# Two-layer transformer forward pass with attention mixers and convolved gated feed-forward

A Trainium2 kernel in Tile, and a series of changes to it. Each change is traced through the code, then its result is given.

The kernel runs a forgetting-attention layer and a dilated-attention layer over 1024 tokens, each followed by a gated feed-forward network with a short causal convolution. Matrix operands are split into a rounded F32R part, copied on ScalarE, and a residual, subtracted on VectorE; in the projections, three matmuls per operand pair then accumulate in PSUM. The feed-forward up-projection forms each 2×2 block product with seven products into three PSUM banks, `X`, `Q` and `Z`, while GpSimdE combines weight blocks. Its loop runs `part` three steps, `prep` five steps and `load` six steps ahead of each step's use, and interleaves the first two blocks. Tiles come from tagged pools with fixed slot counts, and tracked reads and writes supply the ordering between engines.

## The inputs

The reference program's inputs, by name, type and shape:

~~~text
x: float32 [1, 1024, 1024]
a_w_in: float32 [1, 1024, 3088]
a_b_f: float32 [1, 16]
a_w_out: float32 [1, 1024, 1024]
b_w_q: float32 [1, 1024, 1536]
b_w_out: float32 [1, 512, 1024]
kv_norm_g: float32 [1024]
w_kv: float32 [1024, 3072]
mix_norm_g: float32 [2, 1024]
ffn_norm_g: float32 [2, 1024]
ffn_w_up: float32 [2, 1024, 5632]
ffn_conv_w: float32 [2, 3, 5632]
ffn_conv_b: float32 [2, 5632]
ffn_w_down: float32 [2, 2816, 1024]
final_norm_g: float32 [1024]
~~~

## The kernel

This version passes the check below. Parts that the changes do not touch are left out, as marked.

~~~python
from contextlib import ExitStack, nullcontext
import concourse.bass as bass
import concourse.tile as tile
from concourse import mybir
from concourse.masks import make_identity
from concourse._compat import with_exitstack
F32 = mybir.dt.float32
F32R = mybir.dt.float32r
I32 = mybir.dt.int32
AF = mybir.ActivationFunctionType
ALU = mybir.AluOpType
PSUM = bass.MemoryType.PSUM
DRAM = bass.MemoryType.DRAM
P = 128
S = 1024
D = 1024
KD = D // P
KH = KD // 2
NB = S // P
H2 = 512
D_FF = 2816
NF = D_FF // P
EPS = 1e-6
BIG = 1.0e30
INIT = 3.0e38
A_HEADS = 16
DILS = (1, 4, 16)
NG = len(DILS)
HPG = 8
CHUNKS = (2,) * 9 + (4,)
RATIO_A = 1.0
RATIO_B = 1.5
def slope(g, h):
    return float(2.0 ** (-8.0 * (g * HPG + h + 1) / (NG * HPG)))
def half(hf):
    return slice(hf * H2, (hf + 1) * H2)
def halves(t):
    return t[:, half(0)], t[:, half(1)]
@with_exitstack
def trunk(ctx, tc, x, a_w_in, a_b_f, a_w_out, b_w_q, b_w_out, kv_norm_g, w_kv,
# ... lines 41 to 45 left out
    def pool(stack, name, bufs=1, **kw):
        return stack.enter_context(tc.tile_pool(name=name, bufs=bufs, reuse_waits="tile", **kw))
# ... lines 48 to 52 left out
    ident = const.tile([P, P], F32, name="ident")
    make_identity(nc, ident)
    ones = const.tile([P, 1], F32, name="ones")
    nc.gpsimd.memset(ones, 1.0)
    x_sp = dram.tile([KD, P, S], F32, name="x_sp")
    o_sp = dram.tile([KD, 2, P, S], F32, name="o_sp")
    conv_sp = dram.tile([P, 4, 2 * NF], F32, name="conv_sp")
    aug = dram.tile([A_HEADS, 2, 4, S], F32, name="aug")
    yh = yp.tile([P, KD, S], F32R, name="yh")
    yl = yp.tile([P, KD, S], F32R, name="yl")
    def load_half(src, nk, cols, gain=None):
        raw, wh, wl = (wp.tile([P, H2], dt, name=n, bufs=b)[:, :nk * cols].rearrange(
# ... lines 65 to 74 left out
    def load_cols(w, c0, cols=P, gain=None):
        v = w.rearrange("(k p) c -> p k c", p=P)
        nk = v.shape[1]
        step = H2 // cols if cols >= P else nk
        res = []
        for k in range(0, nk, step):
            n = min(step, nk - k)
            res += load_half(v[:, k:k + n, c0:c0 + cols], n, cols,
                             None if gain is None else gain[:, k:k + n])
        return res
    def mm3(ps, terms):
        n = len(terms)
        for i, ((ah, al), (bh, bl)) in enumerate(terms):
            nc.tensor.matmul(ps, ah, bh, start=(i == 0), stop=False)
            nc.tensor.matmul(ps, ah, bl, start=False, stop=False)
            nc.tensor.matmul(ps, al, bh, start=False, stop=(i == n - 1))
            yield 3 * ps.shape[1]
    def project(ps, w, hf):
        sl = half(hf)
        yield from mm3(ps, [(w[k], (yh[:, k, sl], yl[:, k, sl])) for k in range(len(w))])
    def stream(tasks):
        w = None
        for i, (load, body) in enumerate(tasks):
            w = w or load()
            ahead = tasks[i + 1][0]() if i + 1 < len(tasks) else None
            yield from body(w)
            w = ahead
    def run(gen):
        for _ in gen:
            pass
    def weave(main, filler, ratio, ready=lambda: True):
        due = 0.0
        done = False
        for c in main:
            due = due + c * ratio if ready() else 0.0
            while due > 0 and not done:
                f = next(filler, None)
                done = f is None
                due -= f or 0
        while not done:
            done = next(filler, None) is None
    def split(h, l, src):
        nc.scalar.copy(h, src)
        return nc.vector.tensor_tensor(out=l, in0=src, in1=h.bitcast(F32), op=ALU.subtract).ins
    def rstd(r, ms, t):
        nc.scalar.activation(r, ms, AF.Sqrt)
        nc.vector.reciprocal(r, r)
        nc.vector.scalar_tensor_tensor(out=t, in0=r, scalar=-0.5, in1=r,
                                       op0=ALU.mult, op1=ALU.mult)
        nc.vector.tensor_tensor(out=t, in0=t, in1=ms, op=ALU.mult)
        nc.vector.scalar_tensor_tensor(out=r, in0=t, scalar=1.5, in1=r,
                                       op0=ALU.add, op1=ALU.mult)
    def mean_sq(ms, ss):
        nc.vector.tensor_scalar(out=ms, in0=ss, scalar1=1.0 / D, scalar2=EPS,
                                op0=ALU.mult, op1=ALU.add)
    def square_sums(fp, xT, hf, ds):
        acc, free = halves(fp.tile([P, S], F32, name="ca" if hf else "cg"))
        sq = [half_tile(fp) for _ in range(2)]
        for d in ds:
            nc.scalar.activation(sq[d % 2] if d else acc, xT[:, d, half(hf)], AF.Square)
            if d:
                nc.vector.tensor_tensor(out=acc, in0=acc, in1=sq[d % 2], op=ALU.add)
        return acc, free
    def token_rstd(fp, ps, xT, hf, sums=None):
        acc, free = sums or square_sums(fp, xT, hf, range(KD))
        for b in range(4):
            ins = nc.tensor.matmul(ps[:, b:b + 1], acc[:, b * P:(b + 1) * P], ones,
                                   start=True, stop=True)
        ms, r, t = (fp.tile([P, 4], F32, name=n, bufs=2) for n in ("nms", "nr", "nt"))
        mean_sq(ms, ps[:, 0:4])
        rstd(r, ms, t)
        return r, free, ins.ins
    def feature_rstd(fp, psum, xT, hf, sums=None):
        rt, r, first = token_rstd(fp, psum(), xT, hf, sums)
        ps = psum()
        for b in range(4):
            ins = nc.tensor.transpose(ps[:, b * P:(b + 1) * P],
                                      rt[:, b:b + 1].to_broadcast([P, P]), ident)
        nc.scalar.copy(r, ps)
        return r, (first, ins.ins)
    def gained(y, xT, gain, ds, sl):
        if gain is None:
            return [xT[:, d, sl] for d in ds]
        for i, d in enumerate(ds):
            nc.scalar.activation(y[i], xT[:, d, sl], AF.Identity, scale=gain[:, d:d + 1])
        return y
    def normed(y, xT, gain, d, sl, r):
        if gain is None:
            nc.vector.tensor_tensor(out=y, in0=xT[:, d, sl], in1=r, op=ALU.mult)
        else:
            nc.vector.scalar_tensor_tensor(out=y, in0=xT[:, d, sl], scalar=gain[:, d:d + 1],
                                           in1=r, op0=ALU.mult, op1=ALU.mult)
    def half_tile(fp):
        return fp.tile([P, H2], F32, name="u", bufs=4)
    def mid_tile(fp, name):
        return fp.tile([P, S], F32R, name=name, bufs=3)
    def norm_half(fp, psum, xT, gain, hf, raw):
        sl = half(hf)
        xg = gained(raw[KH:], xT, gain, range(KH, KD), sl)
        r, _ = feature_rstd(fp, psum, xT, hf)
        for k in range(KH):
            normed(raw[k], xT, gain, k, sl, r)
        for k in range(KH):
            nc.gpsimd.tensor_tensor(out=raw[KH + k], in0=xg[k], in1=r, op=ALU.mult)
        for d in range(KD):
            split(yh[:, d, sl], yl[:, d, sl], raw[d])
    def transposed_pv(ap, ptr, po, v, cells, groups):
        tp = ptr.tile([P, H2], F32, name="tp")
        pt = ap.tile([P, 2, H2], F32R, name="pt", bufs=3)
# ... lines 184 to 205 left out
    def softmax(t, sc_cuts, masks, nm, l, rl):
        for ci, ((sc, a, b), m) in enumerate(zip(sc_cuts, masks)):
            nc.vector.tensor_tensor_reduce(
                out=t[:, a:b], in0=sc, in1=m, scale=1.0,
                scalar=INIT if ci == 0 else nm[ci - 1], op0=ALU.add, op1=ALU.min,
                accum_out=nm[ci])
        n = sc_cuts[-1][2]
        nc.scalar.activation(t[:, :n], t[:, :n], AF.Exp, bias=nm[len(sc_cuts) - 1],
                             scale=-1.0, accum_out=l)
        nc.vector.reciprocal(rl, l)
        nc.gpsimd.tensor_scalar(out=t[:, :n], in0=t[:, :n], scalar1=rl, scalar2=1.0,
                                op0=ALU.mult, op1=ALU.mult)
    def add_parts(dst, po, tmp, view=lambda t: t):
        nc.scalar.copy(tmp, po[64:P])
        nc.vector.tensor_tensor(out=dst, in0=view(po[0:64]), in1=view(tmp), op=ALU.add)
    w_in = a_w_in[0]
    def forget_gate(gp, w):
        z = gp.tile([A_HEADS, S], F32, name="z")
        e = gp.tile([A_HEADS, S], F32, name="e")
        one = gp.tile([A_HEADS, S], F32, name="one")
        nc.gpsimd.memset(one, 1.0)
        for hf in range(2):
            ps = pmm.tile([P, H2], F32, name="mm")
# ... lines 229 to 233 left out
        nc.vector.scalar_tensor_tensor(out=e, in0=z, scalar=0.0, in1=e,
                                       op0=ALU.min, op1=ALU.subtract)
        nc.vector.tensor_tensor_scan(out=z, data0=one, data1=e, initial=0.0,
                                     op0=ALU.mult, op1=ALU.add)
        ch = gp.tile([A_HEADS, S], F32R, name="ch")
        cl = gp.tile([A_HEADS, S], F32R, name="cl")
        split(ch, cl, z)
        nh = gp.tile([A_HEADS, S], F32, name="e")
        nl = gp.tile([A_HEADS, S], F32, name="z")
# ... lines 243 to 248 left out
    def head_tiles_a(hp, u):
        heads = []
        for j in range(2):
            t = [hp.tile([P, S], F32R, name=f"{n}{j}") for n in ("s1", "s2", "m1", "m2")]
            nc.sync.dma_start(t[1][64:68].bitcast(F32), aug[2 * u + j, 0])
            nc.sync.dma_start(t[3][64:68].bitcast(F32), aug[2 * u + j, 1])
            heads.append(t)
        return heads
    def project_q_a(heads, w):
        for hf in range(2):
            sl = half(hf)
            ps = pmm.tile([P, H2], F32, name="mm")
            yield from project(ps, w, hf)
            for j, (s1, s2, m1, m2) in enumerate(heads):
                pj = ps[64 * j:64 * j + 64]
                nc.scalar.activation(s1[0:64, sl], pj, AF.Copy, scale=-0.125)
                nc.vector.scalar_tensor_tensor(out=s1[64:P, sl], in0=pj, scalar=-0.125,
                                               in1=s1[0:64, sl].bitcast(F32),
                                               op0=ALU.mult, op1=ALU.subtract)
                nc.vector.tensor_copy(s2[0:64, sl], s1[0:64, sl])
    def project_k_a(heads, w):
        for hf in range(2):
            sl = half(hf)
            ps = pmm.tile([P, H2], F32, name="mm")
            yield from project(ps, w, hf)
            for j, (s1, s2, m1, m2) in enumerate(heads):
                pj = ps[64 * j:64 * j + 64]
                split(m1[0:64, sl], m2[0:64, sl], pj)
                nc.vector.tensor_copy(m1[64:P, sl], m1[0:64, sl])
    def project_v_a(vs, hf, w):
        for b in range(4):
            ps = pmm.tile([P, H2], F32, name="mm")
            sl = slice((4 * hf + b) * P, (4 * hf + b + 1) * P)
            yield from mm3(ps[:, :2 * P],
                           [((yh[:, k, sl], yl[:, k, sl]), w[k]) for k in range(KD)])
            for i in range(2):
                src = ps[:, i * P:(i + 1) * P].rearrange("p (j d) -> p j d", j=2)
                split(vs[i][:, b, :, 0:64], vs[i][:, b, :, 64:P], src)
    def scores_a(ap, psc, head, qg):
        s1, s2, m1, m2 = head
        probs = []
        for i in (2 * qg, 2 * qg + 1):
            n = (i + 1) * P
            qs = slice(i * P, n)
            if n > H2 or i == 2 * qg:
                t = ap.tile([P, S], F32, name="t", bufs=4)
            else:
                t = t[:, H2:]
            nm = ap.tile([P, 4], F32, name="nm", bufs=6)
# ... lines 298 to 300 left out
            for c0, c1 in cuts:
                sc = psc.tile([P, H2], F32, name="sc")
                w = max(c1 - c0, 2 * P)
                nc.tensor.matmul(sc[:, :w], s1[:, qs], m1[:, c0:c0 + w], start=True, stop=False)
                nc.tensor.matmul(sc[:, :w], s2[:68, qs], m2[:68, c0:c0 + w],
                                 start=False, stop=True)
                scs.append((sc[:, :c1 - c0], c0, c1))
                yield 2 * w
# ... lines 309 to 313 left out
    def attend_a(ap, ps_, u, heads, v, last):
        psc, ptr, pov = ps_
        def values(qg, j, probs, o):
            po = pov.tile([P, H2], F32, name="po")
# ... lines 318 to 326 left out
            tmp = ap.tile([P, 2 * P], F32, name="otmp", bufs=1)
# ... lines 328 to 331 left out
        for qg in range(4):
            o = ap.tile([P, 2 * P], F32, name="o", bufs=2)
# ... lines 334 to 340 left out
    QW = NG * HPG * 64
    def by_residue(g, hf):
        d = DILS[g]
        n = S // d
        if d == 1:
            return (lambda t: t), (lambda t: t[:, half(hf)])
        return (lambda t: t.rearrange("p (t r) -> p r t", r=d),
                lambda t: t.rearrange("p (r t) -> p r t", r=d)[:, :, hf * (n // 2):
                                                               (hf + 1) * (n // 2)])
    def in_order(g, t, m):
        d = DILS[g]
        if d == 1:
            return t[:, half(m)]
        return t.rearrange("p (t r) -> p r t", r=d)[:, m * d // 2:(m + 1) * d // 2, :]
    def residues(g):
        d = DILS[g]
        return lambda t: t if d == 1 else t.rearrange("p (r t) -> p r t", r=d // 2)
    def project_v_b(vT, v, g, ptr, w, banks):
        for hf in range(2):
            src, dst = by_residue(g, hf)
            ps = banks(hf)
            yield from project(ps, w, hf)
            nc.scalar.copy(dst(vT), src(ps))
            yield 0
        for b4 in range(2):
            tp = ptr.tile([P, H2], F32, name="tp")
            for b in range(4):
                nc.tensor.transpose(tp[:, b * P:(b + 1) * P],
                                    vT[:, (4 * b4 + b) * P:(4 * b4 + b + 1) * P], ident)
            dst = v[:, 4 * b4:4 * b4 + 4]
            split(dst[:, :, :, 0:64], dst[:, :, :, 64:P],
                  tp.rearrange("p (b j d) -> p b j d", b=4, j=2))
    def project_q_b(heads, g, w, banks):
        for hf in range(2):
            src, dst = by_residue(g, hf)
            ps = banks(hf)
            yield from project(ps, w, hf)
            for j, (s1, m1, m2) in enumerate(heads):
                pj = src(ps[64 * j:64 * j + 64])
                nc.scalar.activation(dst(s1[0:64]), pj, AF.Copy, scale=-0.125)
                nc.vector.scalar_tensor_tensor(out=dst(s1[64:P]), in0=pj, scalar=-0.125,
                                               in1=dst(s1[0:64]).bitcast(F32),
                                               op0=ALU.mult, op1=ALU.subtract)
            yield 0
    def project_k_b(heads, g, w, banks):
        for hf in range(2):
            src, dst = by_residue(g, hf)
            ps = banks(hf)
            yield from project(ps, w, hf)
            for j, (s1, m1, m2) in enumerate(heads):
                split(dst(m1[0:64]), dst(m2[0:64]), src(ps[64 * j:64 * j + 64]))
            yield 0
        for s1, m1, m2 in heads:
            nc.vector.tensor_copy(m1[64:P], m1[0:64])
            nc.vector.tensor_copy(m2[64:P], m2[0:64])
    def scores_b(ap, psc, p, g, j, head, nm, ls, m):
        s1, m1, m2 = head
        bias = ap.tile([P, 2 * P], F32, name="bias", bufs=2)
        nc.gpsimd.tensor_scalar(out=bias[:, :P] if g == 2 else bias,
                                in0=dist2 if g == 2 else dist, scalar1=float(DILS[g]),
                                scalar2=slope(g, 2 * p + j), op0=ALU.mult, op1=ALU.mult)
        rl = ap.tile([P, 4], F32, name="rl", bufs=2)
        cell = {}
        for b in range(4 * m, 4 * m + 4):
# ... lines 405 to 407 left out
            sc = psc.tile([P, H2], F32, name="sc")
            qs = slice(b * P, (b + 1) * P)
            ks = slice(ws * P, (ws + 2) * P)
            nc.tensor.matmul(sc[:, :2 * P], s1[:, qs], m1[:, ks], start=True, stop=False)
            nc.tensor.matmul(sc[:, :2 * P], s1[:, qs], m2[:, ks], start=False, stop=True)
            c0 = (lo - ws) * P
            t = ap.tile([P, 2 * P], F32, name="t", bufs=8)
# ... lines 415 to 422 left out
    def attend_b(ap, ps_, p, g, heads, v, og, nm, ls, each_half):
        psc, ptr, pov = ps_
        def values(m, j, cell):
            js = slice(64 * j, 64 * j + 64)
            po = pov.tile([P, H2], F32, name="po")
# ... lines 428 to 439 left out
            tmp = ap.tile([P, H2], F32, name="otmp", bufs=1)
# ... lines 441 to 451 left out
    def merge_b(ap, psc, ls, os, hf):
        sl = half(hf)
        lt = []
        for g in range(NG):
            tp = psc.tile([P, H2], F32, name="sc")
# ... lines 457 to 459 left out
            for i, b in enumerate(blocks):
                if i % 4 == 0:
                    lx = ap.tile([P, 4, 2, 64], F32, name="lx", bufs=2)
# ... lines 463 to 467 left out
                if g == 0:
                    nc.tensor.transpose(tp[:, i * P:(i + 1) * P], lb, ident)
                elif g == 1:
                    nc.tensor.transpose(tpr[:, i], lb, ident)
                else:
                    for r in range(2):
                        nc.tensor.matmul(tpr[:, 2 * b + r], lb,
                                         ident[:, 64 * r + 32 * hf:64 * r + 32 * hf + 32],
                                         start=True, stop=True)
            lt.append(tp)
        mx = ap.tile([P, 4, 2, 64], F32, name="lx", bufs=2).rearrange("p b j d -> p (b j d)")
        e = [ap.tile([P, H2], F32, name=f"e{g}") for g in range(NG)]
# ... lines 480 to 482 left out
        for g in range(NG):
            nc.vector.tensor_tensor(out=e[g], in0=lt[g], in1=mx, op=ALU.subtract)
            nc.scalar.activation(e[g], e[g], AF.Exp)
        nc.gpsimd.tensor_tensor(out=mx, in0=e[0], in1=e[1], op=ALU.add)
        nc.gpsimd.tensor_tensor(out=mx, in0=mx, in1=e[2], op=ALU.add)
        for i in range(4):
            c = slice(i * P, (i + 1) * P)
            nc.vector.reciprocal(mx[:, c], mx[:, c])
        for g in range(NG):
            eng = nc.gpsimd if g == 0 else nc.vector
            eng.tensor_tensor(out=e[g], in0=os[g][:, sl], in1=e[g], op=ALU.mult)
        nc.vector.tensor_tensor(out=e[1], in0=e[1], in1=e[2], op=ALU.add)
        nc.vector.tensor_tensor(out=e[0], in0=e[0], in1=e[1], op=ALU.add)
        nc.vector.tensor_tensor(out=e[0], in0=e[0], in1=mx, op=ALU.mult)
        return e[0]
    placed = []
    def emit_o(ap, k, c, o, last):
        sl = slice(c * 2 * P, (c + 1) * 2 * P)
        if last:
            split(yh[:, k, sl], yl[:, k, sl], o)
            placed.append((k, c))
            return
        parts = [ap.tile([P, 2 * P], F32R, name=n) for n in ("oh", "ol")]
        split(*parts, o)
        for i, t in enumerate(parts):
            nc.sync.dma_start(o_sp[k, i][:, sl], t.bitcast(F32))
    def reload(xT, n):
        for hf in range(2):
            sl = half(hf)
            for k in range(n):
                nc.sync.dma_start(yh[:, k, sl].bitcast(F32), o_sp[k, 0][:, sl])
                nc.sync.dma_start(yl[:, k, sl].bitcast(F32), o_sp[k, 1][:, sl])
            for d in range(KD):
                nc.sync.dma_start(xT[:, d, sl], x_sp[d][:, sl])
    def blocks_done(gen):
        d = 0
        for n in gen:
            if n == 0:
                yield d
                d += 1
    def out_proj(w_out, hf, xT):
        def body(d, w):
            ps = pmm.tile([P, H2], F32, name="mm")
            yield from project(ps, w, hf)
            nc.vector.tensor_tensor(out=xT[:, d, half(hf)], in0=ps, in1=xT[:, d, half(hf)],
                                    op=ALU.add)
            yield 0
        return stream([(lambda d=d: load_cols(w_out, d * P), lambda w, d=d: body(d, w))
                       for d in range(KD)])
    def sides(y3):
        lo, hi, t0, t1 = slice(0, KH), slice(KH, KD), half(0), half(1)
        res = {n: (yh[:, k, t], yl[:, k, t])
               for n, k, t in (("B11", lo, t0), ("T1", lo, t1), ("B21", hi, t0), ("B22", hi, t1))}
        for n in ("T2", "T3", "T4"):
            res[n] = tuple(y3.tile([P, KH, H2], F32R, name=n + p) for p in "hl")
        return res
    def first_half(fp, psum, xT, gain, B, raw):
        norm_half(fp, psum, xT, gain, 0, raw)
        for k in range(KH):
            nc.gpsimd.tensor_tensor(out=raw[KH + k], in0=raw[KH + k], in1=raw[k],
                                    op=ALU.subtract)
            for n, src in (("T2", raw[k]), ("T4", raw[KH + k])):
                nc.sync.dma_start(B[n][1][:, k].bitcast(F32), src)
    def second_half(fp, psum, xT, gain, B, raw, sums):
        sl = half(1)
        b11, diff = (B[n][1].bitcast(F32) for n in ("T2", "T4"))
        b12, b22 = raw[:KH], gained(raw[KH:], xT, gain, range(KH, KD), sl)
        r, steps = feature_rstd(fp, psum, xT, 1, sums)
        def part(n, k, src):
            return split(B[n][0][:, k], B[n][1][:, k], src)
        for k in range(KH):
            normed(b12[k], xT, gain, k, sl, r)
        for k in range(KH):
            t1 = half_tile(fp)
            nc.vector.tensor_tensor(out=t1, in0=b12[k], in1=b11[:, k], op=ALU.subtract)
            part("T1", k, t1)
        t3 = b12
        for k in range(KH):
            with tc.issue_after(done) if k else nullcontext():
                nc.gpsimd.tensor_tensor(out=b22[k], in0=b22[k], in1=r, op=ALU.mult)
            done = nc.gpsimd.tensor_tensor(out=t3[k], in0=b22[k], in1=b12[k],
                                           op=ALU.subtract).ins
        for k in range(KH):
            t2 = half_tile(fp)
            nc.vector.tensor_tensor(out=t2, in0=t3[k], in1=b11[:, k], op=ALU.add)
            last = part("T2", k, t2)
        with tc.issue_after(last):
            for k in range(KH):
                part("T3", k, t3[k])
        with tc.issue_after(done):
            for k in range(KH):
                t4 = half_tile(fp)
                nc.gpsimd.tensor_tensor(out=t4, in0=diff[:, k], in1=t3[k], op=ALU.subtract)
                with tc.issue_after(last):
                    part("T4", k, t4)
        with tc.issue_after(last):
            for k in range(KH):
                part("B22", k, b22[k])
        return steps
    LOAD, PREP, SPLIT = 6, 5, 3
    def ffn(l, xT, fp, psu, y3, B, norm):
# ... lines 584 to 587 left out
        def blocks(t):
            return t.rearrange("p (k c) -> p k c", c=P)
        def tap(c, fb, hf):
            u = half_tile(fp)
            a = hf * H2
            nc.scalar.activation(u, c[:, half(hf)], AF.Identity, bias=cw[:, 3, fb:fb + 1],
                                 scale=cw[:, 2, fb:fb + 1])
            for i in (1, 2):
                t = max(a, i)
                nc.vector.scalar_tensor_tensor(out=u[:, t - a:], in0=c[:, t - i:a + H2 - i],
                                               scalar=cw[:, 2 - i, fb:fb + 1], in1=u[:, t - a:],
                                               op0=ALU.mult, op1=ALU.add)
            return u
        def hl():
            return [wp.tile([P, H2], F32R, name=n, bufs=6) for n in ("wh", "wl")]
        def up(f):
            raw, w, t, ps = {}, {}, {}, {}
            pairs = {}
            def load(*names):
                for n in names:
                    block, half_ = n[1], int(n[2]) - 1
                    if f != 1:
                        raw[n] = (wp.tile([P, H2], F32, name="wraw", bufs=3) if block == "1" else
                                  fp.tile([P, H2], F32, name="fraw", bufs=2))
                    else:
                        if block not in pairs:
                            pairs[block] = mid_tile(fp, "mh" if block == "1" else "ml")
                        raw[n] = halves(pairs[block].bitcast(F32))[half_]
                    fb = f if block == "1" else NF + f
                    nc.sync.dma_start(blocks(raw[n]), wu[:, half_ * KH:half_ * KH + KH,
                                                         fb * P:(fb + 1) * P])
            def prep(n):
                w[n] = hl()
                def combine(dst, a, b, op):
                    nc.gpsimd.tensor_tensor(out=raw[dst], in0=raw[a], in1=raw[b], op=op)
                if n == "S1":
                    raw[n] = fp.tile([P, H2], F32, name="sraw", bufs=2)
                    combine(n, "A21", "A22", ALU.add)
                elif n == "S4":
                    raw[n] = raw["A12"]
                    combine(n, "A12", "A11", ALU.add)
                    combine(n, n, "S1", ALU.subtract)
                elif n == "S2":
                    raw[n] = raw["S1"]
                    combine(n, "S1", "A11", ALU.subtract)
                elif n == "S3":
                    raw[n] = raw["A21"]
                    combine(n, "A11", "A21", ALU.subtract)
            def part(n):
                split(*w[n], raw[n])
            def product(n, bn, bank, start):
                if start:
                    ps[bank] = psu.tile([P, H2], F32, name="up")
                (ah, al), (bh, bl) = w[n], B[bn]
                for k in range(KH):
                    c = slice(k * P, (k + 1) * P)
                    for i, (a, b) in enumerate(((ah, bh), (ah, bl), (al, bh))):
                        nc.tensor.matmul(ps[bank], a[:, c], b[:, k],
                                         start=(start and k == 0 and i == 0),
                                         stop=(k == KH - 1 and i == 2),
                                         skip_group_check=True)
            def tile_of(n):
                if n not in t:
                    t[n] = fp.tile([P, S], F32, name=n)
                return halves(t[n])
            def snap(n, hf, bank):
                nc.scalar.copy(tile_of(n)[hf], ps[bank])
            def add(n, hf, bank, n1, hf1):
                nc.vector.tensor_tensor(out=tile_of(n)[hf], in0=ps[bank], in1=tile_of(n1)[hf1],
                                        op=ALU.add)
            def gate(hf):
                t["gate", hf] = u = tap(t["cg"], NF + f, hf)
                nc.scalar.activation(u, u, AF.Silu)
            def middle(hf):
                if f not in mids:
                    if f < NF - 1:
                        mids[f] = [mid_tile(fp, n) for n in ("mh", "ml")]
                    else:
                        m = y3.tile([P, KH, H2], F32R, name="T2h").rearrange("p k t -> p (k t)")
                        mids[f] = [m[:, :S], m[:, S:]]
                u = tap(t["ca"], f, hf)
                nc.vector.tensor_tensor(out=u, in0=u, in1=t["gate", hf], op=ALU.mult)
                split(*(m[:, half(hf)] for m in mids[f]), u)
            def c11():
                snap("cg", 0, "X")
                add("ca", 0, "Q", "cg", 0)
            none = lambda: None
            return [
                (lambda: load("A11"), "A11",
                 lambda: product("A11", "B11", "X", True)),
                (lambda: load("A12"), "A12",
                 lambda: (product("A12", "B21", "Q", True), f != 1 and c11())),
                (lambda: load("A21", "A22"), "S1",
                 lambda: (product("S1", "T1", "Z", True), f != 1 and snap("cg", 1, "Z"))),
                (none, "S4",
                 lambda: (f == 1 and (c11(), snap("cg", 1, "Z")), product("S4", "B22", "Z", False), snap("ca", 1, "Z"))),
                (none, "S2",
                 lambda: (product("S2", "T2", "X", False), add("ca", 1, "X", "ca", 1))),
                (none, "S3",
                 lambda: (product("S3", "T3", "X", False), add("cg", 1, "X", "cg", 1))),
                (none, "A22",
                 lambda: (product("A22", "T4", "X", False), snap("cg", 0, "X"),
                          gate(0), middle(0), gate(1), middle(1))),
            ], prep, part
        def up_steps(f):
            steps, prep, part = up(f)
            return [(ld, lambda n=n: prep(n), lambda n=n: part(n), use) for ld, n, use in steps]
        def down_step(f0, nf, c0, hfs):
            cols = H2 // nf
            w = []
            def prep():
                w.extend(hl())
                w.append(wp.tile([P, H2], F32, name="wraw", bufs=3))
                nc.sync.dma_start(w[2].rearrange("p (f d) -> p f d", f=nf),
                                  wd[:, f0:f0 + nf, c0:c0 + cols])
            def use():
                for d in range(c0 // P, (c0 + cols) // P):
                    for hf in hfs:
                        sl = half(hf)
                        ps = (pmm.tile([P, H2], F32, name="mm") if len(hfs) > 1 else
                              psu.tile([P, H2], F32, name="up"))
                        terms = []
                        for i in range(nf):
                            c = slice(i * cols + d * P - c0, i * cols + d * P - c0 + P)
                            mh, ml = mids[f0 + i]
                            terms.append(((w[0][:, c], w[1][:, c]), (mh[:, sl], ml[:, sl])))
                        run(mm3(ps, terms))
                        nc.vector.tensor_tensor(out=xT[:, d, sl], in0=ps, in1=xT[:, d, sl],
                                                op=ALU.add)
            return lambda: None, prep, lambda: split(*w), use
        first = [up_steps(f) for f in range(2)]
        steps = [first[f][i] for i0, i1 in ((0, 2), (2, 3), (3, 7)) for f in range(2)
                 for i in range(i0, i1)]
        done = 2
        f0 = 0
        for nf in CHUNKS:
            ahead = f0 + nf + 1 if f0 + nf + CHUNKS[-1] < NF else NF if f0 + nf == NF else f0 + nf + 1
            while done < min(ahead, NF):
                steps += up_steps(done)
                done += 1
            if f0 + nf < NF:
                steps += [down_step(f0, nf, c, (0, 1)) for c in range(0, D, H2 // nf)]
            else:
                for hf in range(2):
                    steps += [down_step(f0, nf, c, (hf,)) for c in range(0, D, H2 // nf)]
            f0 += nf
        n = len(steps)
        for i in range(-LOAD, n):
            if i == 0:
                first, second = norm()
            if 0 <= i + SPLIT < n:
                steps[i + SPLIT][2]()
            if 0 <= i + PREP < n:
                steps[i + PREP][1]()
            if i + LOAD < n:
                steps[i + LOAD][0]()
            if 1 <= i <= 3:
                with tc.issue_after(first if i == 1 else second):
                    steps[i][3]()
            elif i >= 0:
                steps[i][3]()
            if i in (n - 1 - D * CHUNKS[-1] // H2, n - 1):
                yield int(i == n - 1)
    def finish(fp, psum, y3, xT, hf):
        rt, _, _ = token_rstd(fp, psum(), xT, hf)
        if hf == 0:
            finish.gain = g = y3.tile([P, KH, H2], F32R, name="T4h").bitcast(F32) \
                .rearrange("p k t -> p (k t)")[:, :D]
            nc.sync.dma_start(g, final_norm_g.rearrange("(o d) -> o d", o=1).to_broadcast([P, D]))
        for b in range(4):
            tb = 4 * hf + b
            xn = y3.tile([P, KH, H2], F32R, name=("T3h", "T3l")[b % 2]).bitcast(F32) \
# ... lines 760 to 771 left out
    with ExitStack() as st:
# ... lines 773 to 778 left out
        NP = A_HEADS // 2
        heads, vals = {}, {}
        def tasks_a(u):
            def q(w):
                heads[u] = head_tiles_a(hp_l if u % 2 else hp_r, u)
                yield from project_q_a(heads[u], w)
            def v(uu, hf, w):
                vals[uu, hf] = [vp.tile([P, 4, 2, P], F32R, name="v", bufs=6) for _ in range(2)]
                yield from project_v_a(vals[uu, hf], hf, w)
            def lv(uu):
                return load_cols(w_in, 2 * D + uu * 2 * P, cols=2 * P)
            def end(w):
                yield None
            ts = [(lambda: load_cols(w_in, u * P), q),
                  (lambda: load_cols(w_in, D + u * P), lambda w: project_k_a(heads[u], w))]
            if u == 0:
                ts += [(lambda: lv(0), lambda w, hf=hf: v(0, hf, w)) for hf in range(2)]
            elif u < NP - 1:
                uu, hf = (u + 1) // 2, (u + 1) % 2
                ts.append((lambda: lv(uu), lambda w: v(uu, hf, w)))
            return ts + [(lambda: True, end)]
        with ExitStack() as s0:
            p0 = pool(s0, "first")
            xins = []
            g0 = p0.tile([P, D], F32, name="g0")
            for tb in range(NB):
                xin = p0.tile([P, D], F32, name="xin", bufs=NB)
# ... lines 806 to 809 left out
                y = p0.tile([P, D], F32, name="y", bufs=2)
                sm = p0.tile([P, 4], F32, name="sm", bufs=2)
# ... lines 812 to 817 left out
                for hd in range(2):
                    tp = psc.tile([P, H2], F32, name="sc")
# ... lines 820 to 824 left out
                    split(yh[sl], yl[sl], tp.rearrange("p (k t) -> p k t", k=4))
            gp = pool(s0, "gate")
            b_f = gp.tile([A_HEADS, 1], F32, name="b_f")
            nc.sync.dma_start(b_f, a_b_f.rearrange("o h -> h o"))
# ... lines 829 to 833 left out
            for tb, xin in enumerate(xins):
                for hd in range(2):
                    tp = ptr.tile([P, H2], F32, name="tp")
# ... lines 837 to 840 left out
                    xo = p0.tile([P, 4, P], F32, name="xo", bufs=2)
# ... lines 842 to 844 left out
            rows = gp.tile([40, P], F32, name="rows")
# ... lines 846 to 848 left out
            gains = const.tile([P, 40], F32, name="gains")
            tp = ptr.tile([P, H2], F32, name="tp")
# ... lines 851 to 855 left out
            for l in range(2):
                crow = gp.tile([2 * NF, 4, P], F32, name="crow")
# ... lines 858 to 860 left out
                taps = const.tile([P, 4, 2 * NF], F32, name="conv") if l == 0 else \
                    gp.tile([P, 4, 2 * NF], F32, name="conv")
                conv[l] = taps if l == 0 else conv_sp
                tp = ptr.tile([P, H2], F32, name="tp")
# ... lines 865 to 871 left out
        causal = ap.tile([P, H2], F32, name="causal")
        nc.gpsimd.memset(causal, 0.0)
        nc.gpsimd.affine_select(out=causal, in_=causal, compare_op=ALU.is_ge, fill=BIG,
                                base=H2 - P, pattern=[[-1, H2]], channel_multiplier=1)
        for u in range(NP):
            if u == NP - 1:
                right.close()
                xT = pool(right, "xA", side="right").tile([P, KD, S], F32, name="xT")
# ... lines 880 to 884 left out
    def after_mixer(st, l, w_out, xT):
        fp = pool(st, f"ffn{l}")
        y3 = pool(st, f"y3{l}")
        B = sides(y3)
        psu = pool(st, f"psu{l}", bufs=6, space=PSUM)
        def mm():
            return pmm.tile([P, H2], F32, name="mm")
        raw = [h for _ in range(2) for n in ("mh", "ml")
               for h in halves(mid_tile(fp, n).bitcast(F32))]
        first_half(fp, lambda: psu.tile([P, H2], F32, name="up"), xT, g_ffn[l], B, raw)
# ... lines 895 to 898 left out
    with ExitStack() as st:
        for hf, fp, mm, y3 in after_mixer(st, 0, a_w_out[0], xT):
            for d in range(KD):
                nc.sync.dma_start(x_sp[d][:, half(hf)], xT[:, d, half(hf)])
            raws = [y3.tile([P, KH, H2], F32R, name=("T3", "T4")[hf] + p).bitcast(F32)
# ... lines 904 to 906 left out
    taps = const.tile([P, 4, 2 * NF], F32, name="conv")
    nc.sync.dma_start(taps, conv[1])
    conv[1] = taps
    with ExitStack() as st:
# ... lines 911 to 919 left out
        dist_i = ap.tile([P, 2 * P], F32, name="bias", bufs=2).bitcast(I32)
        nc.gpsimd.iota(dist_i, pattern=[[-1, 2 * P]], base=P, channel_multiplier=1)
        dist = ap.tile([P, 2 * P], F32, name="dist")
        nc.gpsimd.tensor_copy(dist, dist_i)
        nc.gpsimd.affine_select(out=dist, in_=dist, compare_op=ALU.is_ge, fill=BIG,
                                base=P, pattern=[[-1, 2 * P]], channel_multiplier=1)
        nc.gpsimd.affine_select(out=dist, in_=dist, compare_op=ALU.is_ge, fill=BIG,
                                base=0, pattern=[[1, 2 * P]], channel_multiplier=-1)
        dist2 = ap.tile([P, P], F32, name="dist2")
        nc.gpsimd.tensor_copy(dist2, dist[:, P:])
        nc.gpsimd.memset(dist2[64:P, 0:64], BIG)
        units = [(p, g) for p in range(HPG // 2) for g in (2, 1, 0)]
        heads, vals = {}, {}
        def tasks_b(i):
            p, g = units[i]
            base = (g * HPG + 2 * p) * 64
            def banks(n):
                def bank(hf):
                    if i == 0 and n + hf in (1, 2):
                        return psc.tile([P, H2], F32, name="sc")
                    return pmm.tile([P, H2], F32, name="mm")
                return bank
            def v(w):
                vT = vtp.tile([P, S], F32, name="vT")
                vals[i] = ap.tile([P, NB, 2, P], F32R, name="v", bufs=2)
                yield from project_v_b(vT, vals[i], g, ptr, w, banks(0))
            def q(w):
                hp = hp_l if i % 2 else hp_r
                heads[i] = [[hp.tile([P, S], F32R, name=f"{n}{j}") for n in ("s1", "m1", "m2")]
                            for j in range(2)]
                yield from project_q_b(heads[i], g, w, banks(1))
            def k(w):
                yield from project_k_b(heads[i], g, w, banks(2))
            def by_halves(ws):
                parts = [f(w) for f, w in zip((v, q, k), ws)]
                for part in parts:
                    for c in part:
                        yield c
                        if c == 0:
                            break
                for part in parts:
                    yield from part
            def end(w):
                yield None
# ... lines 964 to 966 left out
            if i == 0:
                return [(lambda: [ld() for ld in loads], by_halves), (lambda: True, end)]
            return list(zip(loads, (v, q, k))) + [(lambda: True, end)]
        filler = stream([t for i in range(len(units)) for t in tasks_b(i)])
        while next(filler) is not None:
            pass
        for i, (p, g) in enumerate(units):
            last = i == len(units) - 1
            if g == 2:
                nm, ls = (ap.tile([P, NG, 2, NB], F32, name=n, bufs=2) for n in ("nm", "ls"))
                ogs = [ap.tile([P, S], F32, name=f"og{q}", bufs=1 + (q == 2)) for q in range(NG)]
            def lse(sl):
                nc.scalar.activation(ls[sl], ls[sl], AF.Ln)
                nc.vector.tensor_tensor(out=ls[sl], in0=ls[sl], in1=nm[sl], op=ALU.subtract)
            def out_half(m):
                o = merge_b(ap, psc, ls, ogs, m)
                for c in range(2):
                    emit_o(ap, p, 2 * m + c, o[:, c * 2 * P:(c + 1) * 2 * P], last)
            def each_half(m):
                if g == 0 and last:
                    if m == 0:
                        lse((slice(None), slice(1, NG)))
                    lse((slice(None), 0, slice(None), slice(4 * m, 4 * m + 4)))
                    out_half(m)
                elif g == 0 and m == 1:
                    lse((slice(None),))
                    for hf in range(2):
                        out_half(hf)
            if last:
                right.close()
                xT = pool(right, "xB", side="right").tile([P, KD, S], F32, name="xT")
# ... lines 998 to 1006 left out
_INS = ["x", "a_w_in", "a_b_f", "a_w_out", "b_w_q", "b_w_out", "kv_norm_g", "w_kv",
        "mix_norm_g", "ffn_norm_g", "ffn_w_up", "ffn_conv_w", "ffn_conv_b", "ffn_w_down",
        "final_norm_g"]
_OUTS = [((1, 1024, 1024), "float32")]
def kernel(**inputs):
    import numpy as _np
    import concourse.bacc as _bacc
    from concourse.bass_utils import run_bass_kernel_spmd as _run
    nc = _bacc.Bacc("TRN2", target_bir_lowering=False, num_devices=1,
                    dynamic_dma_scratch_size=256)
    arrays, args = {}, []
    for name in _INS:
        a = _np.ascontiguousarray(inputs[name])
        arrays[f"in_{name}_dram"] = a
        args.append(nc.dram_tensor(f"in_{name}_dram", a.shape, mybir.dt.from_np(a.dtype),
                                   kind="ExternalInput").ap())
    for i, (shape, dtype) in enumerate(_OUTS):
        dt = mybir.dt.from_np(_np.dtype(dtype))
        args.append(nc.dram_tensor(f"out_{i}_dram", shape, dt, kind="ExternalOutput").ap())
    with tile.TileContext(nc, schedule_with_timeline_sim=True) as tc:
        trunk(tc, *args)
    r = _run(nc, [arrays], core_ids=[0])
    return r.results[0]["out_0_dram"]
~~~

## The check

Each version is built for the chip and then run in the instruction-level simulator with its race detector on. The run must end, and the outputs must be finite and agree with the reference within bounds. A version can fail by a data race (a PSUM bank conflict among them), a semaphore race, a deadlock, NaN or inf, wrong values, a read of memory that it has not written, or a refusal by the build. The simulator fills memory that was never written with NaN and refuses most reads of bytes that still belong to an earlier tile. Tile gives a tile its slot at its first write; tiles of one tag take their slots in the order in which the code first writes them, while other ready work may be reordered; a deadlock over slots is found when the kernel is built.

## Change 1, to the kernel above

~~~diff
--- before.py
+++ after.py
@@ -678,9 +678,10 @@
                 (lambda: load("A12"), "A12",
                  lambda: (product("A12", "B21", "Q", True), f != 1 and c11())),
                 (lambda: load("A21", "A22"), "S1",
-                 lambda: (product("S1", "T1", "Z", True), f != 1 and snap("cg", 1, "Z"))),
+                 lambda: (product("S1", "T1", "Z", True), snap("cg", 1, "Z"),
+                          f == 1 and c11())),
                 (none, "S4",
-                 lambda: (f == 1 and (c11(), snap("cg", 1, "Z")), product("S4", "B22", "Z", False), snap("ca", 1, "Z"))),
+                 lambda: (product("S4", "B22", "Z", False), snap("ca", 1, "Z"))),
                 (none, "S2",
                  lambda: (product("S2", "T2", "X", False), add("ca", 1, "X", "ca", 1))),
                 (none, "S3",
@@ -716,7 +717,7 @@
                                                 op=ALU.add)
             return lambda: None, prep, lambda: split(*w), use
         first = [up_steps(f) for f in range(2)]
-        steps = [first[f][i] for i0, i1 in ((0, 2), (2, 3), (3, 7)) for f in range(2)
+        steps = [first[f][i] for i0, i1 in ((0, 2), (2, 4), (4, 7)) for f in range(2)
                  for i in range(i0, i1)]
         done = 2
         f0 = 0
~~~

The change moves block 1's `c11()` and `snap("cg", 1, "Z")` from its `S4` step to its `S1` step, and interleaves the first two blocks as `(2, 4), (4, 7)`. Two things are to be checked: whether block 0 can release the single `cg` and `ca` slots without waiting on block 1's later work, and whether every `snap("cg", 1, "Z")` reads `Z` between the `S1` and `S4` products.

`tile_of` allocates `fp.tile([P, S], F32, name=n)` with no `bufs`, so `cg` and `ca` have one slot each. Block 0's `S1`, `S4` are steps 4 and 5, block 1's are 6 and 7, and block 0's `S2`, `S3`, `A22` are 8 to 10. Block 1's first write of `cg`, in step 6, waits for `gate(1)` of step 10, and its `ca` waits for `middle(1)` there. Its `S4` product waits too, because it changes the `Z` that the snap reads. Step 7 therefore keeps its `wh`/`wl` pair; with steps 8 to 10 that is four of six. Those three steps add into block 0's own `X`, so block 0 ends and frees both slots.

Step 4 writes `Z` with `start` true and then snaps it; step 5 adds `S4`. Steps 6 and 7 repeat this for block 1, and later blocks run the two consecutively. The tracked read orders each snap after one product and before the other. `Z` is 512 fp32, a whole 2 KiB bank, so no other group's start clears its bits. `c11()` reads block 1's `X` in step 6, before `S2` adds at step 11.

Verdict: it passes the check.

Result: the version passed the check.

## Change 2, on top of change 1

~~~diff
--- before.py
+++ after.py
@@ -618,21 +618,15 @@
                                                          fb * P:(fb + 1) * P])
             def prep(n):
                 w[n] = hl()
-                def combine(dst, a, b, op):
-                    nc.gpsimd.tensor_tensor(out=raw[dst], in0=raw[a], in1=raw[b], op=op)
-                if n == "S1":
+                a, b, op = {"S1": ("A21", "A22", ALU.add), "S2": ("S1", "A11", ALU.subtract),
+                            "S3": ("A11", "A21", ALU.subtract)}.get(n, (None,) * 3)
+                if a:
                     raw[n] = fp.tile([P, H2], F32, name="sraw", bufs=2)
-                    combine(n, "A21", "A22", ALU.add)
-                elif n == "S4":
-                    raw[n] = raw["A12"]
-                    combine(n, "A12", "A11", ALU.add)
-                    combine(n, n, "S1", ALU.subtract)
-                elif n == "S2":
-                    raw[n] = raw["S1"]
-                    combine(n, "S1", "A11", ALU.subtract)
-                elif n == "S3":
-                    raw[n] = raw["A21"]
-                    combine(n, "A11", "A21", ALU.subtract)
+                    nc.gpsimd.tensor_tensor(out=raw[n], in0=raw[a], in1=raw[b], op=op)
+                if n == "S2":
+                    nc.gpsimd.tensor_tensor(out=raw["A12"], in0=raw["A12"], in1=raw["S2"],
+                                            op=ALU.subtract)
+                    raw["S4"] = raw["A12"]
             def part(n):
                 split(*w[n], raw[n])
             def product(n, bn, bank, start):
@@ -678,17 +672,18 @@
                 (lambda: load("A12"), "A12",
                  lambda: (product("A12", "B21", "Q", True), f != 1 and c11())),
                 (lambda: load("A21", "A22"), "S1",
-                 lambda: (product("S1", "T1", "Z", True), snap("cg", 1, "Z"),
-                          f == 1 and c11())),
-                (none, "S4",
-                 lambda: (product("S4", "B22", "Z", False), snap("ca", 1, "Z"))),
+                 lambda: (product("S1", "T1", "Z", True), f == 1 and c11())),
                 (none, "S2",
-                 lambda: (product("S2", "T2", "X", False), add("ca", 1, "X", "ca", 1))),
+                 lambda: (product("S2", "T2", "X", False), snap("ca", 1, "X"))),
                 (none, "S3",
-                 lambda: (product("S3", "T3", "X", False), add("cg", 1, "X", "cg", 1))),
+                 lambda: (product("S3", "T3", "X", False), snap("cg", 1, "X"),
+                          add("cg", 1, "Z", "cg", 1))),
                 (none, "A22",
                  lambda: (product("A22", "T4", "X", False), snap("cg", 0, "X"),
-                          gate(0), middle(0), gate(1), middle(1))),
+                          gate(0), middle(0), gate(1))),
+                (none, "S4",
+                 lambda: (product("S4", "B22", "Z", False), add("ca", 1, "Z", "ca", 1),
+                          middle(1))),
             ], prep, part
         def up_steps(f):
             steps, prep, part = up(f)
~~~

The change gives `S2` and `S3` their own `sraw` tiles, forms `S4` as `A12` minus `S2`, and moves `S4` last with the snaps and adds rearranged. Two things are to be checked: whether the `sraw` tiles, in `prep` order, each find one of two slots free, and whether `ca` and `cg` still receive the same sums from `X` and `Z` at their new read points.

`prep` writes `sraw` in the order block 0 `S1`, `S2`, block 1 `S1`, `S2`, block 0 `S3`, block 1 `S3`. Block 0 takes both slots. Its `S1` is freed by its own split and by the `S2` subtract, whose output already has a slot; its `S2` is freed by its split and the `A12` subtract. Block 1's pair follows, and is freed the same way for the two `S3` tiles. Splits free `sraw`, so block 1's `S2` product, waiting in step 7 for `c11()`, holds only a `wh`/`wl` pair: steps 7 to 10 hold four of six. In later blocks `part("S1")` stands ahead of `prep("S3")` in the same iteration.

After `S2`, `X` is A11·B11 + S2·T2, copied to `ca` half 1. After `S3`, `cg` half 1 takes `X` plus `Z`, where `Z` is still S1·T1. `A22` completes `cg` half 0. `S4` then makes `Z` S1·T1 + S4·B22, added to `ca` half 1 before `middle(1)` reads it. A12 − S2 equals A12 + A11 − S1, so the sums match those of the version it starts from.

Verdict: it passes the check.

Result: the version passed the check.

## Change 3, on top of change 2

~~~diff
--- before.py
+++ after.py
@@ -712,7 +712,7 @@
                                                 op=ALU.add)
             return lambda: None, prep, lambda: split(*w), use
         first = [up_steps(f) for f in range(2)]
-        steps = [first[f][i] for i0, i1 in ((0, 2), (2, 4), (4, 7)) for f in range(2)
+        steps = [first[f][i] for i0, i1 in ((0, 2), (2, 3), (3, 7)) for f in range(2)
                  for i in range(i0, i1)]
         done = 2
         f0 = 0
~~~

The change regroups the first two blocks' steps from `(2, 4), (4, 7)` to `(2, 3), (3, 7)`, so both `S1` steps precede block 0's `S2`. Two things are to be checked: whether block 0's `S2` can get one of the two `sraw` slots when both blocks' `S1` come first, and whether block 1's `c11()` can obtain `cg` and `ca` after block 0's last reads.

`sraw` has `bufs=2`, and `prep` now asks for it in the order block 0 `S1`, block 1 `S1`, block 0 `S2`, block 0 `S3`, block 1 `S2`. The two `S1` tiles fill both slots. Block 0's `S2` writes a new tile while reading `raw["S1"]`, so the first slot cannot be freed until that very subtract has run. The second slot holds block 1's `S1`, which block 1's `S2` subtract must still read; that subtract writes an `sraw` tile two places behind block 0's `S2`. Each slot thus waits on an instruction that itself waits for a slot, with 0 of 2 free, and the circle closes.

Block 1's `c11()` is in step 5, and needs `cg` after `gate(1)` in step 8 and `ca` after `middle(1)` in step 9. Steps 6 to 9 need no bank of block 1, so this wait makes no circle alone. But block 0's `S2` weights are never formed, its `X` is never completed, and `gate(1)` never runs. `cg` stays held, and block 0's `A11`, `A12`, `A21` and `A22` keep their `wraw` and `fraw` slots, starving block 2's loads after its `A11`.

Verdict: it deadlocks.

Result: the version deadlocked.

~~~text
DeadlockException: Deadlock detected!
Tile conv_13218 (needed by I-13219, InstDMACopy from kernel.py::904) is waiting for a slot of tag 'conv' (without tag= or offset=, a tile's tag is its name) of pool 'const' (bufs=1); all of that tag's slots are held by conv_997.
Tile fraw_8013 (needed by I-8014, InstDMACopy from kernel.py::617) is waiting for a slot of tag 'fraw' (without tag= or offset=, a tile's tag is its name) of pool 'ffn0' (bufs=2); all of that tag's slots are held by fraw_7675, fraw_7677.
Tile sraw_7811 (needed by I-7812, InstTensorTensor from kernel.py::625) is waiting for a slot of tag 'sraw' (without tag= or offset=, a tile's tag is its name) of pool 'ffn0' (bufs=2); all of that tag's slots are held by sraw_7683, sraw_7792.
[cut]
~~~

## Change 4, to the kernel above

~~~diff
--- before.py
+++ after.py
@@ -716,7 +716,7 @@
                                                 op=ALU.add)
             return lambda: None, prep, lambda: split(*w), use
         first = [up_steps(f) for f in range(2)]
-        steps = [first[f][i] for i0, i1 in ((0, 2), (2, 3), (3, 7)) for f in range(2)
+        steps = [first[f][i] for i0, i1 in ((0, 2), (2, 4), (4, 7)) for f in range(2)
                  for i in range(i0, i1)]
         done = 2
         f0 = 0
~~~

The change regroups the first two blocks' steps from `(2, 3), (3, 7)` to `(2, 4), (4, 7)`, so block 1's `S1` and `S4` precede block 0's `S2`, `S3` and `A22`. Two things are to be checked: whether block 0 can finish with `cg` and `ca` while block 1's `c11()` awaits their slots, and whether the six `wh`/`wl` slots suffice while block 1's `S4` product is pending.

Block 1's `S4` lambda, now step 7, begins with `c11()`, whose first write needs the one `cg` slot; block 0's `S2`, `S3`, `A22` are steps 8 to 10. These add into block 0's own `X` and finish with `gate` and `middle`, the last readers of block 0's `cg` and `ca`. They start no new bank: X, Q, X, Q, Z, Z already fill the six of `psu`. `S2` reuses `raw["S1"]` in place, so the two blocks need just two `sraw` tiles for two slots. Block 0 therefore finishes without block 1, and `c11()` gets both slots.

The pending `S4` product holds step 7's `wh`/`wl` pair, since `snap("cg", 1, "Z")` must read `Z` first. Steps 8, 9 and 10 bring the count to four of six; steps 11 and 12 take the other two, and nothing block 0 needs stands behind them. The in-place rewriting stays ordered: block 0's `S1` is split at iteration 1, read for `S4` at 0 and overwritten at 3; block 1's at 3, 2 and 6. `c11()` reads block 1's `X` before step 11 adds `S2`.

Verdict: it passes the check.

Result: the version passed the check.
